# A change to a kernel

A Trainium2 kernel in Tile for eight cores. Each change is traced through the code before it is run; then its result is given, and at the end why.

## The inputs

From the reference program:

~~~python
D_MODEL = 1024
BATCH = 1
SEQ = 512
DEPTH = 1
N_META = 16
D_FF = 2816
RET_HEADS = 4
RET_DK = 256
RET_DV = 512
RET_CHUNK = 128
ATT_HEADS = 8
ATT_DH = 128
IDX_HEADS = 8
IDX_DH = 64
TOPK_MAX = 256
DSA_QBLOCK = 32
ROPE_THETA = 10000.0
EPS = 1e-6
RET_QK = RET_HEADS * RET_DK
RET_V = RET_HEADS * RET_DV
ATT_W = ATT_HEADS * ATT_DH
IDX_Q = IDX_HEADS * IDX_DH
IN_SPLITS = (RET_QK, RET_QK, RET_V, RET_V, ATT_W, ATT_W, ATT_W, IDX_Q, IDX_DH, IDX_HEADS, D_MODEL, D_MODEL)
D_IN = sum(IN_SPLITS)
kernel_name = 'hybrid_retention_dsa_macaron'
_drawn_inputs = setup_float32
def setup_float32(seed: int = 0) -> dict:
    key = jax.random.key(0)
    ks = jax.random.split(key, 16)
    f32 = jnp.float32
    def dense(k, fan_in, fan_out):
        return jax.random.normal(k, (DEPTH, fan_in, fan_out), f32) * fan_in ** -0.5
    def gain(k, shape):
        return 1.0 + 0.02 * jax.random.normal(k, shape, f32)
    return {
        'x': jax.random.normal(ks[0], (BATCH, SEQ, D_MODEL), f32),
        'meta_tokens': jax.random.normal(ks[1], (N_META, D_MODEL), f32),
        'ffn1_norm': gain(ks[2], (DEPTH, D_MODEL)),
        'ffn1_w_gate': dense(ks[3], D_MODEL, D_FF),
        'ffn1_w_up': dense(ks[4], D_MODEL, D_FF),
        'ffn1_w_down': dense(ks[5], D_FF, D_MODEL),
        'mix_norm': gain(ks[6], (DEPTH, D_MODEL)),
        'w_in': dense(ks[7], D_MODEL, D_IN),
        'w_ret_out': dense(ks[8], RET_V, D_MODEL),
        'w_att_out': dense(ks[9], ATT_W, D_MODEL),
        'w_mix_out': dense(ks[10], D_MODEL, D_MODEL),
        'ffn2_norm': gain(ks[11], (DEPTH, D_MODEL)),
        'ffn2_w_gate': dense(ks[12], D_MODEL, D_FF),
        'ffn2_w_up': dense(ks[13], D_MODEL, D_FF),
        'ffn2_w_down': dense(ks[14], D_FF, D_MODEL),
        'final_norm': gain(ks[15], (D_MODEL,)),
    }
def setup_float32(seed=0):
    import zlib
    import numpy as np
    out = dict(_drawn_inputs(seed))
    spreads = {}
    factors = {'ffn1_norm': 5.001, 'mix_norm': 3.563, 'ffn2_norm': 7.467, 'final_norm': 2.86}
    for name, (base, spread) in spreads.items():
        noise = np.random.default_rng([zlib.crc32(name.encode()), seed]).standard_normal(out[name].shape)
        drawn = base * np.exp(spread * noise) if base else spread * noise
        out[name] = __import__('jax').numpy.asarray(drawn.astype(out[name].dtype))
    for name, factor in factors.items():
        out[name] = (out[name] * factor).astype(out[name].dtype)
    return out
def setup_inputs():
    return {k: jnp.asarray(v).astype(jnp.bfloat16) for k, v in setup_float32(0).items()}
~~~

## The kernel

This version passes the check below. Parts that the changes do not touch are left out, as marked.

~~~python
import ml_dtypes
import numpy as np
import concourse.bass as bass
from concourse import mybir
from concourse.kernels.custom_comms import mesh
from concourse.kernels.custom_comms.operand import DstId, remote_transfer
from concourse.libnrt import PhysicalAddress, get_dma_mask_from_physical, logical_to_physical_core_id
BF = mybir.dt.bfloat16
HF = mybir.dt.float16
F32 = mybir.dt.float32
ALU = mybir.AluOpType
ACTF = mybir.ActivationFunctionType
AX = mybir.AxisListType
N_META = 16
SEQ = 512
T = SEQ + N_META
EPS = 1e-6
NEG = -1e30
HALVES = ((0, 256), (256, 272))
NT = (32, 34)
O_RQ, O_RK, O_RV, O_RG = 0, 1024, 2048, 4096
O_AQ, O_AK, O_AV = 6144, 7168, 8192
O_IQ, O_IK, O_IW, O_GR, O_GA = 9216, 9728, 9792, 9800, 10824
def input_shard_spec():
    c = ("core_a", "core_b", "hbm")
    return {
        "ffn1_w_gate": (None, None, c),
        "ffn1_w_up": (None, None, c),
        "ffn1_w_down": (None, c, None),
        "ffn2_w_gate": (None, None, c),
        "ffn2_w_up": (None, None, c),
        "ffn2_w_down": (None, c, None),
        "w_ret_out": (None, c, None),
    }
def _tables():
# ... lines 36 to 39 left out
    def rope(d, reps, pp):
        f = (10000.0 ** (-np.arange(0, d, 2, dtype=np.float64) / d)).astype(np.float32)
        ang = (f[:, None] * pp.astype(np.float32)[None, :]).astype(np.float64)
        return np.stack([np.tile(np.cos(ang), (reps, 1)), np.tile(np.sin(ang), (reps, 1))], 1)
# ... lines 44 to 79 left out
def kernel(tc, ins, outs):
    nc = tc.nc
    groups = [list(range(8))]
    tabs = {k: nc.inline_tensor(np.ascontiguousarray(v), name="tab_" + k) for k, v in _tables().items()}
# ... lines 84 to 86 left out
    def xchg(out, in_, stream, rearrange=None, repeat=None, sizes=None):
        mesh.tile_mesh_einops_device(
            tc, out, in_, rearrange=rearrange, repeat=repeat, sizes=sizes, replica_groups=groups, stream=stream
        )
# ... lines 91 to 111 left out
    ):
        def acc(shape, dt=F32, name="acc"):
            return PS.tile(shape, dt, name=name, tag="acc")
        def aux(shape, dt=F32, name="aux"):
            return PX.tile(shape, dt, name=name, tag="aux")
        def tf(shape, name):
            return TM.tile(shape, F32, name=name, tag="f", bufs=4)
        def th(shape, name, dt=HF):
            return TM.tile(shape, dt, name=name, tag="h", bufs=8)
        gate = [None]
        def raw(i):
            return getattr(i, "ins", i)
        def after(inst):
            gate[0] = raw(inst)
        def load(out, in_, eng=None):
            d = (eng or nc.sync).dma_start(out=out, in_=in_)
            if gate[0] is not None:
                tc.add_manual_dep(
                    raw(d),
                    gate[0].name,
                    mybir.DependencyInfo(mybir.DependencyClass.Sync, mybir.DependencyReason.DATA),
                    reason="pace the loads",
                )
                gate[0] = None
            return d
        mm = nc.tensor.matmul
        TT = nc.vector.tensor_tensor
        act_fn = nc.scalar.activation
        def table(name):
            nc.scalar.preload_act_table_set(name)
        LNEXP, SILU, ARS = "natural_log_exp_and_others", "silu_and_others", "abs_reciprocal_sqrt_and_small"
        bigA = S.tile([128, 2, 8, T], BF, name="bigA", tag="A")
        xT, xsq = bigA[:, 0], bigA[:, 1]
        bigB = S.tile([128, 2, 8 * T], HF, name="bigB", tag="B")
        part1 = bigB[:, 1]
        bigC = S.tile([128, 2, 8 * T], HF, name="bigC", tag="C")
        rcv1, u1 = bigC[:, 0], bigC[:, 1]
        bigD = S.tile([128, 2, 8 * T], HF, name="bigD", tag="D")
        u2 = bigD[:, 0]
        wiq = bigD[:, 1, 0:4096].bitcast(BF).rearrange("p (k f) -> p k f", k=8)
        act1 = S.tile([128, 3 * T], HF, name="act1", tag="act")
        def region(ap, hf, k=8):
            lo, n = HALVES[hf]
            return ap[:, k * lo : k * (lo + n)]
        def half(ap, hf, k=8):
            return region(ap, hf, k).rearrange("p (k t) -> p k t", k=k)
        def blocks(ap, hf):
            return region(ap, hf).rearrange("p (R k t) -> p R k t", R=8, k=8)
        with tc.manual_schedule(engines={mybir.EngineType.PE, mybir.EngineType.Activation, mybir.EngineType.SP}):
            nrm = S.tile([32, 128], BF, name="nrm")
            nc.gpsimd.dma_start(out=nrm[0:8, :], in_=ins["ffn1_norm"][0].rearrange("(k p) -> k p", p=128))
            trib = S.tile([128, 2, 128], BF, name="trib")
            nc.gpsimd.dma_start(out=trib[:], in_=tabs["trib"][:])
            wg1 = W.tile([128, 8, 352], BF, name="wg1", tag="wg")
            wu1 = W.tile([128, 8, 352], BF, name="wu1", tag="wu")
            wd1 = W.tile([128, 3, 1024], BF, name="wd1", tag="wd")
            for kk in range(4):
                nc.sync.dma_start_transpose(
                    out=xT[:, 2 * kk : 2 * kk + 2, 0:SEQ], in_=ins["x"][0][:, 256 * kk : 256 * kk + 256]
                )
            nc.sync.dma_start_transpose(out=xT[:, :, SEQ:T], in_=ins["meta_tokens"][:, :])
            wgr = ins["ffn1_w_gate"][0].rearrange("(k p) f -> p k f", p=128)
            wur = ins["ffn1_w_up"][0].rearrange("(k p) f -> p k f", p=128)
            for kk in range(4):
                eng = nc.sync if kk else nc.scalar
                load(wg1[:, 2 * kk : 2 * kk + 2, :], wgr[:, 2 * kk : 2 * kk + 2, :], eng)
                load(wu1[:, 2 * kk : 2 * kk + 2, :], wur[:, 2 * kk : 2 * kk + 2, :], eng)
            def load_down(wd, src):
                load(wd[:, 0:2, :], src[0:256, :].rearrange("(j p) d -> p j d", p=128))
                load(wd[32:128, 2, :], src[256:352, :])
            eyes = S.tile([128, 2, 128], HF, name="eyes")
            load(eyes[:], tabs["eyes"][:])
            for i, nm in enumerate(("mix_norm", "ffn2_norm", "final_norm")):
                v = ins[nm] if nm == "final_norm" else ins[nm][0]
                load(nrm[8 * i + 8 : 8 * i + 16, :], v.rearrange("(k p) -> k p", p=128))
            eye16, i4 = eyes[:, 0, :], eyes[:, 1, :]
            tri, eyeb = trib[:, 0, :], trib[:, 1, :]
            nc.gpsimd.memset(wd1[0:32, 2, :], 0.0)
            load_down(wd1, ins["ffn1_w_down"][0])
            win = ins["w_in"][0].rearrange("(k p) f -> p k f", p=128)
            def load_win(name, off, n, mul=None, div=1, tag=None):
                t = W.tile([128, 8, n], BF, name=name, tag=tag or name)
                idx = off if mul is None else (pid // div if div > 1 else pid) * mul + off
                load(t[:], win[:, :, bass.ds(idx, n)] if mul is not None else win[:, :, off : off + n])
                return t
            wik = W.tile([128, 8, 2, 64], BF, name="wik")
            load(wik[:, :, 0, :], win[:, :, O_IK : O_IK + 64])
            load(wik[:, :, 1, :], win[:, :, O_IK : O_IK + 64])
            rot = S.tile([128, 2, 128], HF, name="rot")
            load(rot[:], tabs["rot"][:])
            ctab = {
                "att": S.tile([128, 2, T], HF, name="c_att", tag="c_att"),
                "ret": S.tile([128, 2, T], BF, name="c_ret", tag="c_ret"),
            }
            cown = S.tile([128, 2, 64], HF, name="cown")
            load(cown[:], tabs["idx_own"][bass.ds(pid, 1)].rearrange("o p c t -> (o p) c t"))
            wak = load_win("wak", O_AK, 128, 128)
            load(ctab["att"][:], tabs["att"][:])
            wiw = load_win("wiw", O_IW, 8)
            load(wiq, win[:, :, O_IQ : O_IQ + 512])
            onesb = S.tile([128, 128], BF, name="onesb")
            nc.gpsimd.memset(onesb[:], 1.0)
            epst = S.tile([128, 1], F32, name="epst")
            nc.vector.memset(epst[:], EPS)
            gT = S.tile([128, 32], F32, name="gT")
            def gains(i):
                return gT[:, 8 * i : 8 * i + 8]
            def gain_b(i, n):
                return gains(i).unsqueeze(2).to_broadcast([128, 8, n])
            zb = S.tile([128, 512], BF, name="zb")
            nc.vector.memset(zb[:], 0.0)
            wps = aux([128, 512], name="warm")
            def warm(n):
                for _ in range(n):
                    mm(wps[:], lhsT=onesb[:], rhs=zb[:], start=True, stop=True, skip_group_check=True)
            warm(8)
            pg = aux([128, 8], BF)
            nc.tensor.transpose(pg[:], nrm[0:8, :], eyeb[0:8, 0:8])
            nc.vector.tensor_copy(out=gT[:, 0:8], in_=pg[:])
            def rsqrt_act(out, in_, scale):
                act_fn(out=out, in_=in_, func=ACTF.Abs_reciprocal_sqrt, scale=scale, bias=epst[0 : out.shape[0], :])
            table(ARS)
            for k in range(8):
                parts = (slice(0, SEQ),) if k < 6 else (slice(0, 256), slice(256, SEQ))
                for c in parts:
                    if k % 2 == 0:
                        act_fn(out=xsq[:, k, c], in_=xT[:, k, c], func=ACTF.Square)
                    else:
                        TT(out=xsq[:, k, c], in0=xT[:, k, c], in1=xT[:, k, c], op=ALU.mult)
            act_fn(out=xsq[:, :, SEQ:T], in_=xT[:, :, SEQ:T], func=ACTF.Square)
            r1 = S.tile([128, 1, T], HF, name="r1")
            def ss_norm(hf):
                lo, n = HALVES[hf]
                ps = acc([128, 272], name="ss1")
                for k in range(8):
                    mm(ps[:, 0:n], lhsT=onesb[:], rhs=xsq[:, k, lo : lo + n], start=k == 0, stop=k == 7)
                    if hf == 0 and k in (1, 3):
                        warm(1)
                rsqrt_act(r1[:, 0, lo : lo + n], ps[:, 0:n], 1.0 / 1024)
            ss_norm(0)
            warm(1)
            for k in range(8):
                nc.vector.scalar_tensor_tensor(
                    out=half(u1, 0)[:, k, :], in0=xT[:, k, 0:256], scalar=gT[:, k : k + 1], in1=r1[:, 0, 0:256],
                    op0=ALU.mult, op1=ALU.mult,
                )
            ss_norm(1)
            xgm = S.tile([128, 8, 16], F32, name="xgm")
            TT(out=xgm[:], in0=xT[:, :, SEQ:T], in1=gain_b(0, 16), op=ALU.mult)
            table(SILU)
            u1b = half(u1, 1)
            for k in range(8):
                nc.vector.scalar_tensor_tensor(
                    out=u1b[:, k, :].rearrange("p (S t) -> p S t", S=8)[:, :, 0:32],
                    in0=xT[:, k, 256:512].rearrange("p (S t) -> p S t", S=8), scalar=gT[:, k : k + 1],
                    in1=r1[:, 0, 256:512].rearrange("p (S t) -> p S t", S=8), op0=ALU.mult, op1=ALU.mult,
                )
            for j in range(2):
                TT(
                    out=u1b[:].rearrange("p k (S t) -> p k S t", S=8)[:, :, :, 32 + j],
                    in0=xgm[:].rearrange("p k (S t) -> p k S t", S=8)[:, :, :, j],
                    in1=r1[:, :, SEQ:T].rearrange("p o (S t) -> p o S t", S=8)[:, :, :, j].to_broadcast([128, 8, 8]),
                    op=ALU.mult,
                )
            xown = S.tile([128, 8 * 66], BF, name="xown")
            xo = [xown[:, 0:256].rearrange("p (k t) -> p k t", k=8), xown[:, 256:528].rearrange("p (k t) -> p k t", k=8)]
            nc.vector.tensor_copy(out=xo[0], in_=xT[:, :, bass.ds(pidv * 32, 32)])
            nc.vector.tensor_copy(out=xo[1][:, :, 0:32], in_=xT[:, :, bass.ds(pidv * 32 + 256, 32)])
            nc.vector.tensor_copy(out=xo[1][:, :, 32:34], in_=xT[:, :, bass.ds(pidv * 2 + SEQ, 2)])
            fcols = ((0, 128), (128, 128), (224, 128))
            def gate_up(hf, j, u, wg, wu, dst, n, dt, mid=None):
                f0, fn = fcols[j]
                pp = []
                for w in (wg, wu):
                    a = acc([128, 272], name="gu")
                    for k in range(8):
                        last = mm(a[:, 0:n], lhsT=w[:, k, f0 : f0 + fn], rhs=u(k), start=k == 0, stop=k == 7)
                    pp.append(a)
                    if mid is not None:
                        mid()
                        mid = None
                s = th([128, 272], "gs", dt)
                act_fn(out=s[:, 0:n], in_=pp[0][:, 0:n], func=ACTF.Silu)
                TT(out=dst[:, j, :], in0=s[:, 0:n], in1=pp[1][:, 0:n], op=ALU.mult)
                return last
            def down(ds, wd, act, dst, n, scale):
                for d in ds:
                    a = acc([128, 272], name="dn")
                    for j in range(3):
                        mm(a[:, 0:n], lhsT=wd[:, j, d * 128 : d * 128 + 128], rhs=act[:, j, :], start=j == 0, stop=j == 2)
                    src = a[:, 0:n].rearrange("p (S t) -> p S t", S=8)
                    if d % 2 == 0:
                        last = nc.scalar.mul(out=dst[:, :, d, :], in_=src, mul=scale)
                    else:
                        last = nc.vector.tensor_scalar(out=dst[:, :, d, :], in0=src, scalar1=scale, scalar2=None, op0=ALU.mult)
                return last
            def gu1(hf, j, mid=None):
                n = HALVES[hf][1]
                return gate_up(hf, j, lambda k: half(u1, hf)[:, k, :], wg1, wu1, half(act1[:], hf, 3), n, HF, mid)
            def down1(hf, ds):
                return down(ds, wd1, half(act1[:], hf, 3), blocks(part1, hf), HALVES[hf][1], 0.5)
            def e1(hf):
                xchg(
                    region(rcv1, hf).rearrange("p (R f) -> p R f", R=8), region(part1, hf).rearrange("p (S f) -> p S f", S=8),
                    f"e1{hf}", rearrange="R p S f -> S p R f",
                )
            h1own = S.tile([128, 8, 64], F32, name="h1own")
            uown = S.tile([128, 8, 2, 64], HF, name="uown", tag="uown")
            u2o = S.tile([128, 8 * 66], HF, name="u2o")
            def reduce1(hf):
                n = 8 * NT[hf]
                hp = acc([128, 8, NT[hf]], name="hp")
                flat = hp[:].rearrange("p k t -> p (k t)")
                mm(flat, lhsT=eyeb, rhs=xo[hf].rearrange("p k t -> p (k t)"), start=True, stop=False)
                rv = region(rcv1, hf).rearrange("p (R f) -> p R f", R=8)
                for r in range(8):
                    last = mm(flat, lhsT=eye16, rhs=rv[:, r, :], start=False, stop=r == 7)
                hsq = th([128, 8, NT[hf]], "hsq", BF)
                act_fn(out=hsq[:], in_=hp[:], func=ACTF.Square)
                hg = tf([128, 8, NT[hf]], "hg")
                TT(out=hg[:], in0=hp[:], in1=gain_b(1, NT[hf]), op=ALU.mult)
                return hp, hsq, hg, last
            def finish1(hf, st):
# ... lines 335 to 337 left out
                for k in range(8):
                    mm(ps[:, 0:nt], lhsT=onesb[:], rhs=hsq[:, k, :], start=k == 0, stop=k == 7)
                r2 = TM.tile([128, 1, 34], F32, name="r2", tag="r2", bufs=2)
                rsqrt_act(r2[:, 0, 0:nt], ps[:, 0:nt], 1.0 / 1024)
                uo = u2o[:, 0:256] if hf == 0 else u2o[:, 256:528]
                o = uo.rearrange("p (k t) -> p k t", k=8)
                TT(out=o, in0=hg[:], in1=r2[:, :, 0:nt].to_broadcast([128, 8, nt]), op=ALU.mult)
                xchg(region(u2, hf).rearrange("p (R f) -> p R f", R=8), uo, f"e2{hf}", repeat="R p f -> S p R f")
                for b in range(2):
                    nc.vector.tensor_copy(out=uown[:, :, b, hf * 32 : hf * 32 + 32], in_=o[:, :, 0:32])
                nc.scalar.copy(out=h1own[:, :, hf * 32 : hf * 32 + 32], in_=hp[:, :, 0:32])
            gua = [[acc([128, 256], name="gua") for _ in range(2)] for _ in range(3)]
            for k in range(8):
                for j, (f0, fn) in enumerate(fcols):
                    for w, a in zip((wg1, wu1), gua[j]):
                        mm(a[:], lhsT=w[:, k, f0 : f0 + fn], rhs=half(u1, 0)[:, k, :], start=k == 0, stop=k == 7)
            for j in range(3):
                gs = th([128, 272], "gs")
                act_fn(out=gs[:, 0:256], in_=gua[j][0][:], func=ACTF.Silu)
                TT(out=half(act1[:], 0, 3)[:, j, :], in0=gs[:, 0:256], in1=gua[j][1][:], op=ALU.mult)
            pg2 = aux([128, 32], BF)
            nc.tensor.transpose(pg2[:], nrm[:], eyeb[0:32, 0:32])
            nc.vector.tensor_copy(out=gT[:, 8:32], in_=pg2[:, 8:32])
            wao = S.tile([128, 8, 1024], BF, name="wao", tag="A")
            def load4(w, nm, qs):
                for q in qs:
                    sl = slice(2 * q, 2 * q + 2)
                    load(w[:, sl, :], ins[nm][0].rearrange("(k p) d -> p k d", p=128)[:, sl, :])
            after(gu1(1, 0))
            load4(wao, "w_att_out", range(2))
            down1(0, range(8))
            e1(0)
            m1 = gu1(1, 1)
            after(m1)
            wv = W.tile([128, 8, 384], BF, name="wv")
            load(wv[:, :, 0:256], win[:, :, bass.ds(pid * 256 + O_RV, 256)])
            load(wv[:, :, 256:384], win[:, :, bass.ds(pid * 128 + O_AV, 128)])
            waq = load_win("waq", O_AQ, 128, 128)
            gu1(1, 2)
            table(ARS)
            st0 = reduce1(0)
            down1(1, range(2))
# ... lines 380 to 382 left out
            def u2c(hf, k, meta=False):
                v = blocks(u2, hf)[:, :, k, :]
                return v if meta or hf == 0 else v[:, :, 0:32]
            pend = []
            def flush():
                q = pend[:]
                pend.clear()
                for f in q:
                    f()
            def proj(w, hf, meta=False, name="pj"):
                a = acc([128, 272], name=name)
                n = 272 if meta and hf else 256
                for k in range(8):
                    last = mm(a[:, 0:n], lhsT=w(k), rhs=u2c(hf, k, meta), start=k == 0, stop=k == 7)
                proj.last = last
                flush()
                return a[:, 0:n]
            def tabv(ap, hf, meta):
                if hf == 0:
                    return ap[:, 0:256].rearrange("p (R t) -> p R t", R=8)
                v = ap[:, 256:528].rearrange("p (R t) -> p R t", R=8)
                return v if meta else v[:, :, 0:32]
            def b3(ap):
                return ap.rearrange("p (R t) -> p R t", R=8)
            def evac16(a):
                n = a.shape[1]
                x = th([128, 272], "x16")
                nc.scalar.copy(out=x[:, 0:n], in_=a)
                return x[:, 0:n]
            def rope_rot(out, x16, cos, sin, ridx, mout=None):
                n = x16.shape[1]
                def go():
                    p = aux([128, 272], name="rotp")
                    mm(p[:, 0:n], lhsT=rot[:, ridx, :], rhs=x16, start=True, stop=True)
                    t1, t2 = th([128, 272], "rt1"), th([128, 272], "rt2")
                    TT(out=b3(t1[:, 0:n]), in0=b3(x16), in1=cos, op=ALU.mult)
                    TT(out=b3(t2[:, 0:n]), in0=b3(p[:, 0:n]), in1=sin, op=ALU.mult)
                    if mout is None:
                        TT(out=out, in0=t1[:, 0:n], in1=t2[:, 0:n], op=ALU.add)
                    else:
                        for o, sl in ((out, slice(0, 32)), (mout, slice(32, 34))):
                            TT(out=b3(o), in0=b3(t1[:, 0:n])[:, :, sl], in1=b3(t2[:, 0:n])[:, :, sl], op=ALU.add)
                pend.append(go)
            ikown = S.tile([128, 64], HF, name="ikown")
            ikall = S.tile([128, 8, 64], HF, name="ikall", tag="ikT")
            kv = S.tile([128, 512 + 656], HF, name="kv", tag="kv")
            nc.gpsimd.memset(kv[:, 1040:1168], 0.0)
            aqT = S.tile([128, SEQ], HF, name="aqT")
            vR = S.tile([128, 4, 256], BF, name="vR")
            vRm = S.tile([16, 256], BF, name="vRm")
            def do_ak(hf):
                a = proj(lambda k: wak[:, k, :], hf, meta=True)
                ct = ctab["att"]
                o = 512 * hf
                rope_rot(
                    kv[:, o : o + 256], evac16(a), tabv(ct[:, 0, :], hf, True), tabv(ct[:, 1, :], hf, True), 0,
                    mout=kv[:, 768:784] if hf else None,
                )
# ... lines 441 to 455 left out
            uns = {}
            def do_v(hf, mid=None):
                un = uns[hf] if hf in uns else natural(hf)
                for t in range(2):
# ... lines 460 to 475 left out
            def do_aq(hf):
                a = proj(lambda k: waq[:, k, :], hf)
                ct = ctab["att"]
                lo = HALVES[hf][0]
                rope_rot(aqT[:, lo : lo + 256], evac16(a), tabv(ct[:, 0, :], hf, False), tabv(ct[:, 1, :], hf, False), 0)
            qkb = S.tile([128, 2, 2, T], BF, name="qkb", tag="c_idx")
            qk = qkb[:, 0]
            def do_rqk(w, dst, hf, meta):
                lo = HALVES[hf][0]
                xx = []
# ... lines 486 to 504 left out
            rgT = S.tile([128, 2, SEQ], BF, name="rgT", tag="rgT")
            gt = S.tile([128, 2, SEQ], BF, name="gt")
            def do_rg(hf):
                lo = HALVES[hf][0]
                for m in range(2):
                    a = proj(lambda k: wrg[:, k, m * 128 : m * 128 + 128], hf)
                    act_fn(out=rgT[:, m, lo : lo + 256], in_=a, func=ACTF.Silu)
            def do_gates(hf):
                lo = HALVES[hf][0]
                for m in range(2):
                    a = proj(lambda k: wgt[:, k, m, :], hf)
                    act_fn(out=gt[:, m, lo : lo + 256], in_=a, func=ACTF.Tanh, scale=0.5)
            kvall = S.tile([128, 8 * 1168], HF, name="kvall", tag="C")
            kvh = [kvall[:, 0:4096].rearrange("p (R f) -> p R f", R=8), kvall[:, 4096:9344].rearrange("p (R f) -> p R f", R=8)]
            qown = S.tile([128, 8, 2, 32], HF, name="qown")
            gown = S.tile([128, 8, 4, 32], BF, name="gown")
            iqT = S.tile([128, 4, 2, 64], HF, name="iqT")
            nc.gpsimd.memset(iqT[:], 0.0)
            dgw = S.tile([128, 4, 128], HF, name="dgw", tag="dgw")
            iqs = {}
            def iq_a():
# ... lines 526 to 536 left out
                wsel = S.tile([128, 4], F32, name="wsel")
# ... lines 538 to 560 left out
            def score_pair(m, sms_):
                sm = acc([128, SEQ], name="sm")
                mm(sm[:], lhsT=iqT[:, m, :, :].rearrange("p b t -> p (b t)"), rhs=ikall[:].rearrange("p R (h t) -> p h R t", h=2), start=True, stop=True)
                rl = th([128, SEQ], "rl")
                act_fn(out=rl[:], in_=sm[:], func=ACTF.Relu)
                sms_.append(rl)
            def combine(m, rl):
                if m == 0:
                    sc[0] = acc([128, SEQ], name="sc")
                mm(sc[0][:], lhsT=dgw[:, m, :], rhs=rl[:], start=m == 0, stop=m == 3)
            msk = S.tile([128, SEQ], F32, name="msk")
            def topk():
                sfull = S.tile([128, SEQ], F32, name="sfull", tag="sfull")
                TT(out=sfull[:], in0=sc[0][:], in1=mask[:], op=ALU.add)
                wk = [S.tile([128, 256], F32, name=f"wk{i}") for i in range(2)]
                nc.vector.tensor_copy(out=wk[0][0:64, :], in_=sfull[0:64, 0:256])
                nc.vector.tensor_copy(out=wk[0][64:128, :], in_=sfull[64:128, 256:512])
                tops = S.tile([128, 16, 8], F32, name="tops")
# ... lines 579 to 583 left out
                tb = S.tile([64, 128], F32, name="tb")
                nc.vector.tensor_copy(out=tb[:], in_=tops[64:128, :, :].rearrange("p a b -> p (a b)"))
                thr = S.tile([128, 1], F32, name="thr")
                tmx = S.tile([64, 128], F32, name="tmx")
# ... lines 588 to 595 left out
            mask = S.tile([128, SEQ], F32, name="mask", tag="mask")
            load(mask[:], tabs["mask"][bass.ds(pid, 1)].rearrange("o p k -> (o p) k"))
            wqk = W.tile([128, 8, 256], BF, name="wqk", tag="wg")
# ... lines 599 to 610 left out
            wgt = W.tile([128, 8, 2, 128], BF, name="wgt")
            load(wgt[:, :, 0, :], win[:, :, bass.ds(pid * 128 + O_GR, 128)])
            load(wgt[:, :, 1, :], win[:, :, bass.ds(pid * 128 + O_GA, 128)])
            kdec = S.tile([128, 5], F32, name="kdec")
            load(kdec[:], tabs["kdec"][bass.ds(pid // 2, 1)].rearrange("o p c -> (o p) c"))
            tdec = S.tile([64, 8], F32, name="tdec")
            load(tdec[:], tabs["tdec"][bass.ds(pid, 1)].rearrange("o p c -> (o p) c"))
            wro = W.tile([128, 2, 1024], BF, name="wro", tag="wd")
            load(wro[:], ins["w_ret_out"][0].rearrange("(j p) d -> p j d", p=128))
            load4(wao, "w_att_out", range(2, 4))
            wmx = S.tile([128, 8, 1024], BF, name="wmx", tag="B")
            wg2 = W.tile([128, 8, 352], BF, name="wg2", tag="wg")
            wu2 = W.tile([128, 8, 352], BF, name="wu2", tag="wu")
# ... lines 624 to 651 left out
            sTm = S.tile([16, SEQ], BF, name="sTm")
            yg = S.tile([128, 2, 4, 8, 16], BF, name="yg", tag="yg")
            ysq = S.tile([128, 2, 4, 8, 16], BF, name="ysq", tag="ysq")
            part5 = S.tile([128, 4, 1024], BF, name="part5", tag="P")
            rcv5 = S.tile([64, 8, 1024], BF, name="rcv5", tag="D")
            slot = (pidt % 2, 1 - pidt % 2)
            def kq(o, m, lo, hi):
                return qkb[:, bass.ds(slot[o], 1), m, lo:hi].rearrange("p o t -> p (o t)")
            def ret_scores():
                for jt in range(4):
# ... lines 662 to 665 left out
                    st = S.tile([128, SEQ - q0], BF, name=f"sT{jt}")
# ... lines 667 to 673 left out
            def ret_y(m):
                y = acc([128, SEQ], name="yret")
                for jt in range(4):
                    mm(y[:, jt * 128 : SEQ], lhsT=vR[:, jt, m * 128 : m * 128 + 128], rhs=sT[jt][:], start=jt == 0, stop=False)
                mm(y[:], lhsT=vRm[:, m * 128 : m * 128 + 128], rhs=sTm[:], start=False, stop=True)
                perm = lambda ap, h: ap[:, 256 * h : 256 * h + 256].rearrange("p (S j a) -> p S j a", S=8, j=2)
                operm = lambda ap, h: ap[:, m, 2 * h : 2 * h + 2].rearrange("p j S a -> p S j a")
                yc = th([128, SEQ], "yc", BF)
                nc.scalar.copy(out=yc[:], in_=y[:])
                for h in range(2):
                    act_fn(out=operm(ysq, h), in_=perm(y[:], h), func=ACTF.Square)
                    TT(out=operm(yg, h), in0=perm(yc[:], h), in1=perm(rgT[:, m, :], h), op=ALU.mult)
            s5 = S.tile([128, 4, 1], F32, name="s5")
            r5 = S.tile([64, 8, 1], F32, name="r5")
            def ret_sums():
                ps5 = aux([128, 4], name="ps5")
                for i in range(4):
                    for m in range(2):
                        mm(
                            ps5[:, i : i + 1], lhsT=ysq[:, m, i].rearrange("p S a -> p (S a)"), rhs=onesb[:, 0:1],
                            start=m == 0, stop=m == 1, skip_group_check=True,
                        )
                nc.vector.tensor_copy(out=s5[:, :, 0], in_=ps5[:])
                xchg(r5[:], s5[:], "s5", rearrange="R (S a) i d -> S (i a) R d", sizes=dict(S=8, a=16))
            def ret_out(i, dve):
                for h in range(2):
                    a = acc([128, 512], name="ro")
                    for m in range(2):
                        mm(
                            a[:], lhsT=yg[:, m, i].rearrange("p S a -> p (S a)"), rhs=wro[:, m, h * 512 : h * 512 + 512],
                            start=m == 0, stop=m == 1,
                        )
                    if dve[h]:
                        nc.vector.tensor_copy(out=part5[:, i, h * 512 : h * 512 + 512], in_=a[:])
                    else:
                        nc.scalar.copy(out=part5[:, i, h * 512 : h * 512 + 512], in_=a[:])
            def ret_send():
                xchg(rcv5[:], part5[:], "r5", rearrange="R (S a) i d -> S (i a) R d", sizes=dict(S=8, a=16))
            def q_of(h):
                return qown[:, h, :, :].rearrange("p h t -> p (h t)")
            sc_att = 128.0 ** -0.5
            mx = S.tile([128, 4], F32, name="mx")
            nmx = S.tile([128, 4], F32, name="nmx")
            rsum = S.tile([128, 4], F32, name="rsum")
            rinv = S.tile([128, 4], F32, name="rinv")
# ... lines 719 to 736 left out
            def att_exp(m):
                pe = th([128, T], "pe")
                act_fn(
                    out=pe[:], in_=sms[m][:], func=ACTF.Exp, scale=sc_att, bias=nmx[:, m : m + 1],
                    accum_out=rsum[:, m : m + 1],
                )
                nc.vector.reciprocal(out=rinv[:, m : m + 1], in_=rsum[:, m : m + 1])
                dg = TM.tile([128, 128], HF, name="dg", tag="dg", bufs=4)
                nc.vector.tensor_scalar(out=dg[:], in0=eye16, scalar1=rinv[:, m : m + 1], scalar2=None, op0=ALU.mult)
                pes.append(pe)
                dgs.append(dg)
            def att_pt(m):
# ... lines 749 to 759 left out
                ptms = TM.tile([16, 128], HF, name="ptms", tag="ptms", bufs=4)
# ... lines 761 to 779 left out
            sst = S.tile([64, 4], F32, name="sst")
            rst = S.tile([64, 4, 1], F32, name="rst")
            dr = S.tile([64, 4, 64], BF, name="dr")
            pyx = {}
            ya = S.tile([128, 8, 64], BF, name="ya", tag="dgw")
            mg1 = S.tile([128, 8, 64], F32, name="mg1", tag="c_ret")
            mg2 = S.tile([128, 8, 64], F32, name="mg2", tag="sfull")
            mg = S.tile([128, 8, 64], BF, name="mg", tag="ikT")
            def ret_norm():
                r5v = r5[:].rearrange("p (h b) o -> p h (b o)", b=2)
                TT(out=sst[:], in0=r5v[:, :, 0], in1=r5v[:, :, 1], op=ALU.add)
                TT(out=sst[:], in0=sst[:], in1=tdec[:, 4:8], op=ALU.mult)
                t = S.tile([64, 4], F32, name="lnt")
                act_fn(out=t[:], in_=sst[:], func=ACTF.Ln, bias=epst[0:64, :])
                act_fn(out=rst[:, :, 0], in_=t[:], func=ACTF.Exp, scale=-0.5)
                TT(out=rst[:, :, 0], in0=rst[:, :, 0], in1=tdec[:, 0:4], op=ALU.mult)
                TT(
                    out=dr[:], in0=eyeb[0:64, 0:64].unsqueeze(1).to_broadcast([64, 4, 64]),
                    in1=rst[:].to_broadcast([64, 4, 64]), op=ALU.mult,
                )
            def ret_sum():
                pyx["r"] = [acc([128, 4, 64], name="pyr") for _ in range(2)]
                for d in range(8):
                    for r in range(8):
                        mm(
                            pyx["r"][d // 4][:, d % 4, :], lhsT=rcv5[:, r, d * 128 : d * 128 + 128], rhs=dr[:, r // 2, :],
                            start=r == 0, stop=r == 7, skip_group_check=True,
                        )
            def att_out(m):
                nc.vector.tensor_copy(out=ya[:, 2 * m : 2 * m + 2, :], in_=pyy[0][:, 2 * m : 2 * m + 2, :])
                def go():
                    if m == 0:
                        pyx["a"] = acc([128, 8, 64], name="pya")
                    for k in (2 * m, 2 * m + 1):
                        for d in range(8):
                            mm(
                                pyx["a"][:, d, :], lhsT=wao[:, k, d * 128 : d * 128 + 128], rhs=ya[:, k, :],
                                start=k == 0 and d == 0, stop=k == 7, skip_group_check=True,
                            )
                return go
# ... lines 820 to 836 left out
            sms = [S.tile([128, T], F32, name=f"sms{i}", tag=("c_idx", "c_att", "uown", "kT")[i]) for i in range(4)]
            for m in range(4):
                nc.scalar.copy(out=sms[m][:, SEQ:T], in_=pmeta[:, m, :])
            m0 = S.tile([128, 4], F32, name="m0")
# ... lines 841 to 855 left out
            wd2 = W.tile([128, 3, 1024], BF, name="wd2", tag="wd")
# ... lines 857 to 898 left out
            PIECES = ((0, 16), (32, 32), (16, 16))
            h2 = S.tile([128, 8, 64], F32, name="h2", tag="rgT")
            sizes = [64 * n for _, n in PIECES]
            u3 = [S.tile([128, f], BF, name=f"u3_{i}", tag=t) for i, (f, t) in enumerate(zip(sizes, ("r1", "P", "qT")))]
            act2 = S.tile([128, 3 * 512], BF, name="act2", tag="act")
            part7 = [S.tile([128, f], BF, name=f"part7_{i}", tag=t) for i, (f, t) in enumerate(zip(sizes, ("yg", "C", "ysq")))]
            rcv7 = [S.tile([128, f], BF, name=f"rcv7_{i}", tag=t) for i, (f, t) in enumerate(zip(sizes, ("c_ret", "A", "sfull")))]
            base = [0, 16, 48]
            def piece(ap, i, per):
                b, n = base[i], PIECES[i][1]
                return ap[:, per * b : per * (b + n)]
            def send_u3(i):
# ... lines 911 to 923 left out
                r3 = TM.tile([128, 1, n], F32, name="r3", tag="r2", bufs=2)
                rsqrt_act(r3[:, 0, :], ps3[:], 1.0 / 1024)
                u3o = TM.tile([128, 8, n], BF, name="u3o", tag="u3o", bufs=3)
                TT(out=u3o[:], in0=h2g[:], in1=r3[:].to_broadcast([128, 8, n]), op=ALU.mult)
                xchg(
                    u3[i][:].rearrange("p (R f) -> p R f", R=8), u3o[:].rearrange("p k t -> p (k t)"), f"u3{i}",
                    repeat="R p f -> S p R f",
                )
            for i in range(3):
                send_u3(i)
            table(SILU)
            warm(2)
            def gu2(i, j):
                n = PIECES[i][1]
                v = u3[i][:].rearrange("p (R k t) -> p R k t", R=8, k=8)
                a = piece(act2[:], i, 24).rearrange("p (j t) -> p j t", j=3)
                return gate_up(i, j, lambda k: v[:, :, k, :], wg2, wu2, a, 8 * n, BF)
            def down2(i, ds):
                n = PIECES[i][1]
                a = piece(act2[:], i, 24).rearrange("p (j t) -> p j t", j=3)
                return down(ds, wd2, a, part7[i][:].rearrange("p (S k t) -> p S k t", S=8, k=8), 8 * n, 1.0)
            def e7(i):
                r = lambda ap: ap.rearrange("p (S f) -> p S f", S=8)
                xchg(r(rcv7[i][:]), r(part7[i][:]), f"e7{i}", rearrange="R p S f -> S p R f")
            def reduce2(i):
                o, n = PIECES[i]
                sl = slice(o, o + n)
                z = acc([128, 8, n], name="z")
                rv = rcv7[i][:].rearrange("p (R f) -> p R f", R=8)
                for r in range(8):
# ... lines 954 to 961 left out
            def finish2(i, st):
# ... lines 963 to 967 left out
                rz = TM.tile([128, 1, n], F32, name="rz", tag="r2", bufs=2)
# ... lines 969 to 975 left out
            def send_y(i, yb):
# ... lines 977 to 983 left out
                yo = TM.tile([4 * n, 256], BF, name="yo", tag="yo", bufs=2)
                send_y.last = nc.vector.tensor_copy(out=yo[:], in_=yt[:])
                yall = S.tile([4 * n, 8, 256], BF, name=f"yall{i}")
                xchg(yall[:], yo[:], f"y8{i}", repeat="R p f -> S p R f")
                return yall
            def store(i, yall):
                o, n = PIECES[i]
                ov = outs[0][0].rearrange("(h R t) (j d) -> h R (t j) d", h=2, R=8, j=4)[o // 32]
                a = 4 * (o % 32)
                load(ov[:, a : a + 4 * n, :].rearrange("R q d -> q R d"), yall[:])
# ... lines 994 to 1023 left out
~~~

## The check

Each version is built for the chip and then run in the instruction-level simulator with its race detector on. The run must end, and the outputs must be finite and agree with the reference within bounds. A version can fail by a data race, a semaphore race, a deadlock, NaN or inf, wrong values, a read of memory that it has not written, or a refusal by the build. The simulator fills memory that was never written with NaN and refuses most reads of bytes that still belong to an earlier tile. Tile gives a tile its slot at its first write; tiles of one tag take their slots in the order in which the code first writes them, while other ready work may be reordered; a deadlock over slots is found when the kernel is built.

## Change 1, to the kernel above

~~~diff
--- before.py
+++ after.py
@@ -159,23 +159,24 @@
             return region(ap, hf).rearrange("p (R k t) -> p R k t", R=8, k=8)
         with tc.manual_schedule(engines={mybir.EngineType.PE, mybir.EngineType.Activation, mybir.EngineType.SP}):
             nrm = S.tile([32, 128], BF, name="nrm")
-            nc.gpsimd.dma_start(out=nrm[0:8, :], in_=ins["ffn1_norm"][0].rearrange("(k p) -> k p", p=128))
+            nc.sync.dma_start(out=nrm[0:8, :], in_=ins["ffn1_norm"][0].rearrange("(k p) -> k p", p=128))
             trib = S.tile([128, 2, 128], BF, name="trib")
-            nc.gpsimd.dma_start(out=trib[:], in_=tabs["trib"][:])
+            nc.scalar.dma_start(out=trib[:], in_=tabs["trib"][:])
             wg1 = W.tile([128, 8, 352], BF, name="wg1", tag="wg")
             wu1 = W.tile([128, 8, 352], BF, name="wu1", tag="wu")
             wd1 = W.tile([128, 3, 1024], BF, name="wd1", tag="wd")
+            wgr = ins["ffn1_w_gate"][0].rearrange("(k p) f -> p k f", p=128)
+            wur = ins["ffn1_w_up"][0].rearrange("(k p) f -> p k f", p=128)
+            def load_gu(kk, eng):
+                load(wg1[:, 2 * kk : 2 * kk + 2, :], wgr[:, 2 * kk : 2 * kk + 2, :], eng)
+                load(wu1[:, 2 * kk : 2 * kk + 2, :], wur[:, 2 * kk : 2 * kk + 2, :], eng)
             for kk in range(4):
                 nc.sync.dma_start_transpose(
                     out=xT[:, 2 * kk : 2 * kk + 2, 0:SEQ], in_=ins["x"][0][:, 256 * kk : 256 * kk + 256]
                 )
             nc.sync.dma_start_transpose(out=xT[:, :, SEQ:T], in_=ins["meta_tokens"][:, :])
-            wgr = ins["ffn1_w_gate"][0].rearrange("(k p) f -> p k f", p=128)
-            wur = ins["ffn1_w_up"][0].rearrange("(k p) f -> p k f", p=128)
             for kk in range(4):
-                eng = nc.sync if kk else nc.scalar
-                load(wg1[:, 2 * kk : 2 * kk + 2, :], wgr[:, 2 * kk : 2 * kk + 2, :], eng)
-                load(wu1[:, 2 * kk : 2 * kk + 2, :], wur[:, 2 * kk : 2 * kk + 2, :], eng)
+                load_gu(kk, nc.sync if kk > 1 else nc.scalar)
             def load_down(wd, src):
                 load(wd[:, 0:2, :], src[0:256, :].rearrange("(j p) d -> p j d", p=128))
                 load(wd[32:128, 2, :], src[256:352, :])
@@ -220,80 +221,70 @@
                 return gains(i).unsqueeze(2).to_broadcast([128, 8, n])
             zb = S.tile([128, 512], BF, name="zb")
             nc.vector.memset(zb[:], 0.0)
-            wps = aux([128, 512], name="warm")
             def warm(n):
+                wps = aux([128, 512], name="warm")
                 for _ in range(n):
                     mm(wps[:], lhsT=onesb[:], rhs=zb[:], start=True, stop=True, skip_group_check=True)
-            warm(8)
             pg = aux([128, 8], BF)
             nc.tensor.transpose(pg[:], nrm[0:8, :], eyeb[0:8, 0:8])
+            warm(6)
             nc.vector.tensor_copy(out=gT[:, 0:8], in_=pg[:])
             def rsqrt_act(out, in_, scale):
                 act_fn(out=out, in_=in_, func=ACTF.Abs_reciprocal_sqrt, scale=scale, bias=epst[0 : out.shape[0], :])
             table(ARS)
-            for k in range(8):
-                parts = (slice(0, SEQ),) if k < 6 else (slice(0, 256), slice(256, SEQ))
-                for c in parts:
-                    if k % 2 == 0:
-                        act_fn(out=xsq[:, k, c], in_=xT[:, k, c], func=ACTF.Square)
-                    else:
-                        TT(out=xsq[:, k, c], in0=xT[:, k, c], in1=xT[:, k, c], op=ALU.mult)
-            act_fn(out=xsq[:, :, SEQ:T], in_=xT[:, :, SEQ:T], func=ACTF.Square)
-            r1 = S.tile([128, 1, T], HF, name="r1")
-            def ss_norm(hf):
-                lo, n = HALVES[hf]
-                ps = acc([128, 272], name="ss1")
-                for k in range(8):
-                    mm(ps[:, 0:n], lhsT=onesb[:], rhs=xsq[:, k, lo : lo + n], start=k == 0, stop=k == 7)
-                    if hf == 0 and k in (1, 3):
-                        warm(1)
-                rsqrt_act(r1[:, 0, lo : lo + n], ps[:, 0:n], 1.0 / 1024)
-            ss_norm(0)
-            warm(1)
-            for k in range(8):
-                nc.vector.scalar_tensor_tensor(
-                    out=half(u1, 0)[:, k, :], in0=xT[:, k, 0:256], scalar=gT[:, k : k + 1], in1=r1[:, 0, 0:256],
-                    op0=ALU.mult, op1=ALU.mult,
-                )
-            ss_norm(1)
-            xgm = S.tile([128, 8, 16], F32, name="xgm")
-            TT(out=xgm[:], in0=xT[:, :, SEQ:T], in1=gain_b(0, 16), op=ALU.mult)
-            table(SILU)
             u1b = half(u1, 1)
             for k in range(8):
-                nc.vector.scalar_tensor_tensor(
+                g = gT[:, k : k + 1]
+                nc.vector.tensor_scalar(out=half(u1, 0)[:, k, :], in0=xT[:, k, 0:256], scalar1=g, scalar2=None, op0=ALU.mult)
+                nc.vector.tensor_scalar(
                     out=u1b[:, k, :].rearrange("p (S t) -> p S t", S=8)[:, :, 0:32],
-                    in0=xT[:, k, 256:512].rearrange("p (S t) -> p S t", S=8), scalar=gT[:, k : k + 1],
-                    in1=r1[:, 0, 256:512].rearrange("p (S t) -> p S t", S=8), op0=ALU.mult, op1=ALU.mult,
-                )
+                    in0=xT[:, k, 256:512].rearrange("p (S t) -> p S t", S=8), scalar1=g, scalar2=None, op0=ALU.mult,
+                )
+                if k < 7:
+                    act_fn(out=xsq[:, k, 0:SEQ], in_=xT[:, k, 0:SEQ], func=ACTF.Square)
+                else:
+                    TT(out=xsq[:, k, 0:SEQ], in0=xT[:, k, 0:SEQ], in1=xT[:, k, 0:SEQ], op=ALU.mult)
+            act_fn(out=xsq[:, :, SEQ:T], in_=xT[:, :, SEQ:T], func=ACTF.Square)
             for j in range(2):
                 TT(
                     out=u1b[:].rearrange("p k (S t) -> p k S t", S=8)[:, :, :, 32 + j],
-                    in0=xgm[:].rearrange("p k (S t) -> p k S t", S=8)[:, :, :, j],
-                    in1=r1[:, :, SEQ:T].rearrange("p o (S t) -> p o S t", S=8)[:, :, :, j].to_broadcast([128, 8, 8]),
-                    op=ALU.mult,
-                )
+                    in0=xT[:, :, SEQ:T].rearrange("p k (S t) -> p k S t", S=8)[:, :, :, j], in1=gain_b(0, 8), op=ALU.mult,
+                )
+            r1 = S.tile([128, T], HF, name="r1")
+            r1b = r1[:, 256:T].rearrange("p (S t) -> p S t", S=8)
+            ss1 = [aux([128, 272], name=f"ss1{hf}") for hf in range(2)]
+            def ss_mm(k):
+                for hf, (lo, n) in enumerate(HALVES):
+                    mm(ss1[hf][:, 0:n], lhsT=onesb[:], rhs=xsq[:, k, lo : lo + n], start=k == 0, stop=k == 7)
             xown = S.tile([128, 8 * 66], BF, name="xown")
             xo = [xown[:, 0:256].rearrange("p (k t) -> p k t", k=8), xown[:, 256:528].rearrange("p (k t) -> p k t", k=8)]
             nc.vector.tensor_copy(out=xo[0], in_=xT[:, :, bass.ds(pidv * 32, 32)])
             nc.vector.tensor_copy(out=xo[1][:, :, 0:32], in_=xT[:, :, bass.ds(pidv * 32 + 256, 32)])
             nc.vector.tensor_copy(out=xo[1][:, :, 32:34], in_=xT[:, :, bass.ds(pidv * 2 + SEQ, 2)])
             fcols = ((0, 128), (128, 128), (224, 128))
-            def gate_up(hf, j, u, wg, wu, dst, n, dt, mid=None):
+            def gate_up(j, u, wg, wu, n, post, first=acc):
                 f0, fn = fcols[j]
                 pp = []
                 for w in (wg, wu):
-                    a = acc([128, 272], name="gu")
+                    a = first([128, 272], name="gu")
+                    first = acc
                     for k in range(8):
                         last = mm(a[:, 0:n], lhsT=w[:, k, f0 : f0 + fn], rhs=u(k), start=k == 0, stop=k == 7)
                     pp.append(a)
-                    if mid is not None:
-                        mid()
-                        mid = None
+                post(pp[0][:, 0:n], pp[1][:, 0:n])
+                return last
+            def swiglu(g, u, dst, dt):
                 s = th([128, 272], "gs", dt)
-                act_fn(out=s[:, 0:n], in_=pp[0][:, 0:n], func=ACTF.Silu)
-                TT(out=dst[:, j, :], in0=s[:, 0:n], in1=pp[1][:, 0:n], op=ALU.mult)
-                return last
+                n = g.shape[1]
+                act_fn(out=s[:, 0:n], in_=g, func=ACTF.Silu)
+                TT(out=dst, in0=s[:, 0:n], in1=u, op=ALU.mult)
+            def swiglu1(g, u, dst, r):
+                t, s = th([128, 272], "gr"), th([128, 272], "gs")
+                n = g.shape[1]
+                TT(out=t[:, 0:n], in0=g, in1=r, op=ALU.mult)
+                act_fn(out=s[:, 0:n], in_=t[:, 0:n], func=ACTF.Silu)
+                TT(out=s[:, 0:n], in0=s[:, 0:n], in1=r, op=ALU.mult)
+                TT(out=dst, in0=s[:, 0:n], in1=u, op=ALU.mult)
             def down(ds, wd, act, dst, n, scale):
                 for d in ds:
                     a = acc([128, 272], name="dn")
@@ -305,9 +296,11 @@
                     else:
                         last = nc.vector.tensor_scalar(out=dst[:, :, d, :], in0=src, scalar1=scale, scalar2=None, op0=ALU.mult)
                 return last
-            def gu1(hf, j, mid=None):
-                n = HALVES[hf][1]
-                return gate_up(hf, j, lambda k: half(u1, hf)[:, k, :], wg1, wu1, half(act1[:], hf, 3), n, HF, mid)
+            def gu1(j, first=acc):
+                dst = half(act1[:], 1, 3)[:, j, :]
+                return gate_up(
+                    j, lambda k: u1b[:, k, :], wg1, wu1, 272, lambda g, u: swiglu1(g, u, dst, r1[:, 256:T]), first
+                )
             def down1(hf, ds):
                 return down(ds, wd1, half(act1[:], hf, 3), blocks(part1, hf), HALVES[hf][1], 0.5)
             def e1(hf):
@@ -351,10 +344,15 @@
                 for j, (f0, fn) in enumerate(fcols):
                     for w, a in zip((wg1, wu1), gua[j]):
                         mm(a[:], lhsT=w[:, k, f0 : f0 + fn], rhs=half(u1, 0)[:, k, :], start=k == 0, stop=k == 7)
+                if k in (5, 7):
+                    for kk in range(k - 5, k - 1) if k == 5 else range(4, 8):
+                        ss_mm(kk)
+            rsqrt_act(r1[:, 0:256], ss1[0][:, 0:256], 1.0 / 1024)
+            rsqrt_act(r1b[:, :, 0:32], ss1[1][:, 0:256].rearrange("p (S t) -> p S t", S=8), 1.0 / 1024)
+            rsqrt_act(r1b[:, :, 32:34], ss1[1][:, 256:272].rearrange("p (S t) -> p S t", S=8), 1.0 / 1024)
+            table(SILU)
             for j in range(3):
-                gs = th([128, 272], "gs")
-                act_fn(out=gs[:, 0:256], in_=gua[j][0][:], func=ACTF.Silu)
-                TT(out=half(act1[:], 0, 3)[:, j, :], in0=gs[:, 0:256], in1=gua[j][1][:], op=ALU.mult)
+                swiglu1(gua[j][0][:], gua[j][1][:], half(act1[:], 0, 3)[:, j, :], r1[:, 0:256])
             pg2 = aux([128, 32], BF)
             nc.tensor.transpose(pg2[:], nrm[:], eyeb[0:32, 0:32])
             nc.vector.tensor_copy(out=gT[:, 8:32], in_=pg2[:, 8:32])
@@ -363,17 +361,17 @@
                 for q in qs:
                     sl = slice(2 * q, 2 * q + 2)
                     load(w[:, sl, :], ins[nm][0].rearrange("(k p) d -> p k d", p=128)[:, sl, :])
-            after(gu1(1, 0))
+            after(gu1(0, aux))
             load4(wao, "w_att_out", range(2))
             down1(0, range(8))
             e1(0)
-            m1 = gu1(1, 1)
+            m1 = gu1(1)
             after(m1)
             wv = W.tile([128, 8, 384], BF, name="wv")
             load(wv[:, :, 0:256], win[:, :, bass.ds(pid * 256 + O_RV, 256)])
             load(wv[:, :, 256:384], win[:, :, bass.ds(pid * 128 + O_AV, 128)])
             waq = load_win("waq", O_AQ, 128, 128)
-            gu1(1, 2)
+            gu1(2)
             table(ARS)
             st0 = reduce1(0)
             down1(1, range(2))
@@ -937,7 +935,7 @@
                 n = PIECES[i][1]
                 v = u3[i][:].rearrange("p (R k t) -> p R k t", R=8, k=8)
                 a = piece(act2[:], i, 24).rearrange("p (j t) -> p j t", j=3)
-                return gate_up(i, j, lambda k: v[:, :, k, :], wg2, wu2, a, 8 * n, BF)
+                return gate_up(j, lambda k: v[:, :, k, :], wg2, wu2, 8 * n, lambda g, u: swiglu(g, u, a[:, j, :], BF))
             def down2(i, ds):
                 n = PIECES[i][1]
                 a = piece(act2[:], i, 24).rearrange("p (j t) -> p j t", j=3)
~~~

### Trace

1. Hunks, in order.
 - (a) `nrm[0:8]` moves from the gpsimd queue to sync, and `trib` from gpsimd to scalar. `load_gu` replaces the inline loads, with kk 0 and 1 on scalar and kk 2 and 3 on sync.
 - (b) `wps` is now allocated inside `warm` (tag aux). The `pg` transpose goes ahead of `warm(6)`.
 - (c) `u1` becomes x·gain without r1, and xsq is split differently between Activation and Vector. `xgm` and `ss_norm` are dropped. `r1` becomes [128, T] with half 1 permuted. `ss1` is two aux tiles filled by `ss_mm`.
 - (d) `gate_up` takes `post` and `first`. `swiglu` and `swiglu1` are new, using tag h. `gu1` loses `hf`.
 - (e) In the gua loop, `ss_mm` runs at k = 5 and 7, followed by three `rsqrt_act` calls, `table(SILU)` and `swiglu1`.
 - (f) Callers change: `gu1(0, aux)`, `gu1(1)`, `gu1(2)` and `gu2`.

2. Hunk (a). Is any reader of `nrm` or `trib` left without its data? `nc.tensor.transpose(pg[:], nrm[0:8, :], eyeb[0:8, 0:8])` reads both, and each is a Tile-tracked tile whose DMA comes earlier in the code. Rows 8 to 31 still arrive through `load(nrm[8 * i + 8 ...` before the `pg2` transpose. All crossbar transposes stay on `nc.sync`, so there is one stream. The Trainium skill says a transpose next to ordinary DMAs needs nothing. `load_gu` for kk 0..3 covers k pairs 0-1, 2-3, 4-5 and 6-7, so all of wg1 and wu1 is written. `gate[0]` is None here, so no dependency is consumed.

3. Hunk (b), the slots. How many aux banks exist? `gua` holds six acc tiles at once, each padded to a bank, so PS needs at least 6 of the 8 banks. The old `wps` stayed live until the late `warm(2)` while `pg` was also written, so PX has at least 2. That makes them 6 and 2, which is also the most that fits.

4. First-write order in aux by hand: `pg` slot 0, `wps` slot 1, then `ss1[0]` and `ss1[1]`, then `pg2`, then `gu` of `gu1(0, aux)`.
 - `ss1[0]` needs slot 0, freed by the vector copy of `pg`, which waits only for the transpose.
 - `ss1[1]` needs slot 1, freed when the six warm matmuls end, and these are earlier on PE.
 - `pg2` needs `ss1[0]` released, which is the first `rsqrt_act`. It needs `ss_mm(7)`, earlier on PE.
 - `gu` needs `ss1[1]` released, which is rsqrts two and three, with the same origin.
 No PE instruction waits on a later PE instruction, so there is no cycle.

5. Does a later `warm` starve for a slot? Until the late `warm(2)`, the old persistent `wps` left one slot for every other aux tile. Freeing it means one other tile plus a short `wps` still fits in two. `send_u3` is partly left out, but any aux tile it uses ran under the same one-slot condition.

6. Hunk (c), values of `u1`. Half 0: `half(u1, 0)[:, k, :]` is 256 wide and fed by `xT[:, k, 0:256]`. Half 1: `u1b[:, k, :]` is 272 wide, seen as S=8 × 34. Columns 0:32 come from `tensor_scalar`, and columns 32 and 33 from the j loop. For j=0, out is [128, 8(k), 8(S)], in0 is meta columns 0, 2, ..., 14 as [128, 8, 8], and in1 is `gain_b(0, 8)` = [128, 8, 8]. For j=1 it takes the odd columns. All 272 columns are written for every k before `gu1` reads them. The fp32 [128,1] scalar on bf16 input is an ordinary vector operand in SBUF.

7. Is xsq complete? k = 0..6 go on Activation, k = 7 on Vector, columns 0:512 each. Columns 512:528 for all k come from one Square. `ss_mm` reads lo=0, n=256 and lo=256, n=272, ending at 528. Square already ran under `table(ARS)` before the change.

8. Hunk (e), the schedule. k = 5 gives range(0, 4) and k = 7 gives range(4, 8), so kk runs 0..7 once. `start=k == 0` opens each ss1 bank once and `stop=k == 7` closes it. The two groups are open together with six gua groups. Could one `start` clear another group's written-bits? Every tile owns its bank, and the skill confines the clear to the bank holding the output. It cannot.

9. r1 layout. ss1[1] columns 0:256 are tokens 256..511 = S·32 + t, written to `r1b[:, :, 0:32]`. Columns 256:272 are meta = S·2 + t, written to `r1b[:, :, 32:34]`. r1[:, 256:528] is therefore ordered S·34 + t, exactly as u1b. Shapes [128, 8, 32] and [128, 8, 2] match on both sides. The scale 1/1024 and epst bias are unchanged. The ones-matmul gives every partition the same sum, so r1 is valid per token on f-partitions too.

10. Algebra. Is moving r1 behind the matmul exact? gate = r·Σ w·g·x, since r depends on the token only. `swiglu1` gives t = gate_raw·r, s = silu(t), s = s·r, dst = s·u_raw = silu(r·g)·(r·u). Correct, with r applied once to each factor. Magnitude: x·5 against weights of size 1/32 over 1024 terms gives raw values around 5, far inside fp16. The additional fp16 rounding of t and s·r is around 2^-11 relative, comparable to the rounding already in u1. A top-k flip is conceivable but no likelier than before in kind.

11. Operand rules. `TT(out=t, in0=g, in1=r)` has one PSUM input, as does `TT(out=dst, in0=s, in1=u)`. Outputs are SBUF fp16. The in-place s·r has identical patterns for input and output.

12. Tag h, 8 slots. Order is t0, s0, t1, s1, t2, s2, t3, s3, then t4 takes t0's slot, freed by silu 0. s0 is freed by its final TT, which needs only r1 and gua. Nothing here depends on a later tile of the tag.

13. acc order. `gu1(0, aux)`: gate goes in aux. `first = acc` then puts up in acc, which waits for gua[0][0], released by the t TT of j=0; that needs r1 and not later PE work. `down1(0)` tiles then follow as the gua tiles drain. Activation order is rsqrts, SILU load, silu for gua 0..2, silu of gu1(0), then down evacuations, the same order in which PE produces them. No deadlock follows.

14. Table sets. ARS is active for Square and rsqrt, SILU is loaded before the first Silu, and ARS is loaded again after `gu1(2)`, ahead of `reduce1`.

15. Hunks (d) and (f), names. `gu2` passes j, u, wg2, wu2, 8·n and a lambda with `a[:, j, :]`, and `g.shape[1]` is 8·n. `last` is still returned for `after`. `r1`'s tag is still shared with `u3_0`, whose 2048 bytes exceed 1056, so the slot size is unchanged. wao reuses tag A only after xT and xsq readers release it, and those precede gu1(0) or depend on nothing later than it. Printed lines show no reader of `xgm` or of `mid`; lines 380 to 382 are left out.

16. Weighing. No fault was found. The riskiest access is the pair of ss1 tiles taking both aux slots inside the gua loop. It is closed by the first two rsqrts and by `first = acc`, which keep PE waiting only on earlier work. Second is the r1b permutation, closed in step 9. The forecast is a pass, with a remainder for numeric sensitivity and unseen lines.

Verdict before the run: it passes the check (chance of passing: 89 in 100).

### Result

The version passed the check.

## Why change 1 passed

A near version deadlocked:

~~~text
concourse.bass_interp.DeadlockException: Deadlock detected!
Tile kvall_538 (needed by I-651, InstRemoteDMABroadcastHostgenTriggerAnt from custom_comms/mesh.py::135) is waiting for a slot of tag 'C' of pool 's' (bufs=1); all of that tag's slots are held by bigC_117.
Tile ss11_214 (needed by I-241, InstMatmult from kernel.py::258) is waiting for a slot of tag 'aux' of pool 'psx' (bufs=2); all of that tag's slots are held by ss10_213, warm_172.
If the tiles on a line above must be live at the same time, raise bufs= for their tag or give some of them another tag.
[cut]
~~~

From that version to this one:

~~~diff
--- before.py
+++ after.py
@@ -146,5 +146,5 @@
         part1 = bigB[:, 1]
         bigC = S.tile([128, 2, 8 * T], HF, name="bigC", tag="C")
-        rcv1, u1 = bigC[:, 0], bigC[:, 1].bitcast(BF)
+        rcv1, u1 = bigC[:, 0], bigC[:, 1]
         bigD = S.tile([128, 2, 8 * T], HF, name="bigD", tag="D")
         u2 = bigD[:, 0]
@@ -222,11 +222,11 @@
             zb = S.tile([128, 512], BF, name="zb")
             nc.vector.memset(zb[:], 0.0)
-            wps = aux([128, 512], name="warm")
             def warm(n):
+                wps = aux([128, 512], name="warm")
                 for _ in range(n):
                     mm(wps[:], lhsT=onesb[:], rhs=zb[:], start=True, stop=True, skip_group_check=True)
-            warm(8)
             pg = aux([128, 8], BF)
             nc.tensor.transpose(pg[:], nrm[0:8, :], eyeb[0:8, 0:8])
+            warm(6)
             nc.vector.tensor_copy(out=gT[:, 0:8], in_=pg[:])
             def rsqrt_act(out, in_, scale):
@@ -345,7 +345,7 @@
                     for w, a in zip((wg1, wu1), gua[j]):
                         mm(a[:], lhsT=w[:, k, f0 : f0 + fn], rhs=half(u1, 0)[:, k, :], start=k == 0, stop=k == 7)
-                if k % 2:
-                    ss_mm(k - 1)
-                    ss_mm(k)
+                if k in (5, 7):
+                    for kk in range(k - 5, k - 1) if k == 5 else range(4, 8):
+                        ss_mm(kk)
             rsqrt_act(r1[:, 0:256], ss1[0][:, 0:256], 1.0 / 1024)
             rsqrt_act(r1b[:, :, 0:32], ss1[1][:, 0:256].rearrange("p (S t) -> p S t", S=8), 1.0 / 1024)
~~~

The fragile place is the aux pool. The message gives it as `bufs=2`, and the change puts two aux tiles in flight together: `ss1 = [aux([128, 272], name=f"ss1{hf}") for hf in range(2)]`. `ss_mm` writes both before either is read, so both slots must be free by then.

In the near version `wps = aux([128, 512], name="warm")` stands outside `warm`. The late `warm(2)` writes that tile again, so its slot stays held. The message shows this: `ss11_214` waits for tag `aux`, whose slots are held by `ss10_213, warm_172`. The first rsqrt would free `ss10_213`, but it needs `ss_mm` for k = 7, which on PE follows the blocked matmul. The PE order is fixed by `tc.manual_schedule`. The `kvall_538` line on tag `C` is likely a consequence, since `bigC_117` holds u1, which later matmuls read.

Here `def warm(n):` allocates its own `wps`, so the slot is released after `warm(6)`. `pg` goes once its vector copy has run, and `ss1` takes both slots. `pg2` then needs only the first rsqrt, and the `gu` tile of `gu1(0, aux)` only the two after it. The rule, that a slot stays held until its tile's last access, comes from the message and the code.

On a chip. No chip run of this version is shown, and a pass in the simulator leaves that open.

The trace in hindsight. The forecast was right. Step 4 decided it: `pg`, `wps`, `ss1[0]`, `ss1[1]`, `pg2`, `gu` alternate over two slots, and each wait ends in work earlier on PE. Step 3 reached two aux slots by inference; the message's `bufs=2` confirms it. Its six acc banks were not printed.

Step 10, "raw values around 5", recounts: gain about 5, x about 1, weights 1/32, 1024 terms, so about 5. Step 9's r1b order S·34 + t also recounts.

Step 5 rested on `send_u3`, which is partly left out, and step 15 on lines not printed; the pass settles both doubts, as well as step 10's numeric one. Step 16 is wrong in one place: it says that the first two rsqrts close the wait on the `ss1` pair, but `ss1[1]` is read by the second and the third, as step 4 has it, so its slot is free only after the third.

To carry over. When a change makes two tiles of a two-slot tag live together on an engine with fixed order, check that no other tile of that tag has a later use that keeps its slot held.
